# A change to a kernel

A Trainium2 kernel in Tile for eight cores. Each change is traced through the code before it is run; then its result is given, and at the end why.

## The inputs

From the reference program:

~~~python
D_MODEL = 1024
BATCH = 1
SEQ = 512
DEPTH = 2
D_MIX = D_MODEL
SB_HEAD_DIM = 64
SB_HEADS = (D_MIX // 2) // SB_HEAD_DIM
SB_WIDTH = SB_HEADS * SB_HEAD_DIM
SB_BLOCK = 128
GLA_HEADS = 4
GLA_DV = (D_MIX // 2) // GLA_HEADS
GLA_DK = GLA_DV // 2
GLA_K_WIDTH = GLA_HEADS * GLA_DK
GLA_V_WIDTH = GLA_HEADS * GLA_DV
GLA_RANK = 16
GLA_GATE_NORM = 16.0
GLA_CHUNK = 64
D_IN_PROJ = 3 * SB_WIDTH + 2 * GLA_K_WIDTH + 2 * GLA_V_WIDTH + GLA_RANK
N_GROUPS = 4
EXPERTS_PER_GROUP = 8
TOP_K_IN_GROUP = 2
D_EXPERT = 256
N_MOD = 6
EPS = 1e-6
kernel_name = "hybrid_sb_gla_hmoe_adaln"
_drawn_inputs = setup_float32
def setup_float32(seed: int = 0) -> dict:
    key = jax.random.key(0)
    ks = jax.random.split(key, 20)
    f32 = jnp.float32
    nrm = lambda k, shape, s: jax.random.normal(k, shape, f32) * s
    L, D = DEPTH, D_MODEL
    return {
        "x": nrm(ks[0], (BATCH, SEQ, D), 1.0),
        "c": nrm(ks[1], (BATCH, D), 1.0),
        "w_ada": nrm(ks[2], (L, D, N_MOD * D), 0.5 * D ** -0.5),
        "b_ada": nrm(ks[3], (L, N_MOD * D), 0.02),
        "norm_mix": 1.0 + nrm(ks[4], (L, D), 0.02),
        "norm_ffn": 1.0 + nrm(ks[5], (L, D), 0.02),
        "w_in": nrm(ks[6], (L, D, D_IN_PROJ), D ** -0.5),
        "w_gk2": nrm(ks[7], (L, GLA_RANK, GLA_K_WIDTH), GLA_RANK ** -0.5),
        "b_gk": 2.0 + nrm(ks[8], (L, GLA_K_WIDTH), 0.1),
        "q_gain": 1.0 + nrm(ks[9], (L, SB_HEAD_DIM), 0.02),
        "k_gain": 1.0 + nrm(ks[10], (L, SB_HEAD_DIM), 0.02),
        "gla_gain": 1.0 + nrm(ks[11], (L, GLA_DV), 0.02),
        "w_out": nrm(ks[12], (L, D_MIX, D), D_MIX ** -0.5),
        "w_router_grp": nrm(ks[13], (L, D, N_GROUPS), D ** -0.5),
        "b_router_grp": nrm(ks[14], (L, N_GROUPS), 0.01),
        "w_router_exp": nrm(ks[15], (L, D, N_GROUPS * EXPERTS_PER_GROUP), D ** -0.5),
        "b_router_exp": nrm(ks[16], (L, N_GROUPS * EXPERTS_PER_GROUP), 0.01),
        "w_gate": nrm(ks[17], (L, N_GROUPS, EXPERTS_PER_GROUP, D, D_EXPERT), D ** -0.5),
        "w_up": nrm(ks[18], (L, N_GROUPS, EXPERTS_PER_GROUP, D, D_EXPERT), D ** -0.5),
        "w_down": nrm(ks[19], (L, N_GROUPS, EXPERTS_PER_GROUP, D_EXPERT, D), D_EXPERT ** -0.5),
    }
def setup_float32(seed=0):
    import zlib
    import numpy as np
    out = dict(_drawn_inputs(seed))
    spreads = {}
    factors = {'norm_mix': 4.057,
     'norm_ffn': 3.149,
     'b_gk': 3.142,
     'q_gain': 8.0,
     'k_gain': 7.466,
     'gla_gain': 7.547,
     'b_router_grp': 5.635,
     'b_router_exp': 4.292}
    for name, (base, spread) in spreads.items():
        noise = np.random.default_rng([zlib.crc32(name.encode()), seed]).standard_normal(out[name].shape)
        drawn = base * np.exp(spread * noise) if base else spread * noise
        out[name] = __import__('jax').numpy.asarray(drawn.astype(out[name].dtype))
    for name, factor in factors.items():
        out[name] = (out[name] * factor).astype(out[name].dtype)
    return out
def setup_inputs():
    return {k: jnp.asarray(v).astype(jnp.bfloat16) for k, v in setup_float32(0).items()}
~~~

## The kernel

This version passes the check below. Parts that the changes do not touch are left out, as marked.

~~~python
import numpy as np
from concourse import mybir, bass
from concourse.kernels.custom_comms.mesh import (
    tile_mesh_allgather_device,
    tile_mesh_alltoall_device,
)
F32 = mybir.dt.float32
F16 = mybir.dt.float16
BF = mybir.dt.bfloat16
I32 = mybir.dt.int32
ACT = mybir.ActivationFunctionType
OP = mybir.AluOpType
AX = mybir.AxisListType
# ... lines 14 to 17 left out
CAP = 64
# ... lines 19 to 27 left out
def _tables():
    i = np.arange(128)
    a, b = i[:, None], i[None, :]
    same = (a // 64) == (b // 64)
    parts = {
        "ident": (a == b) * 1.0,
# ... lines 34 to 44 left out
        "iota": np.broadcast_to(np.arange(64)[None, :] - BIG, (128, 64)),
# ... lines 46 to 51 left out
def kernel(tc, ins, outs):
    nc = tc.nc
    ve, te, gp, sy = nc.vector, nc.tensor, nc.gpsimd, nc.sync
    tab_np, off = _tables()
    table = nc.inline_tensor(tab_np, name="tables16")
    with tc.sbuf_pool(name="sb", bufs=1) as pool, tc.sbuf_pool(name="wk", bufs=1) as wk, tc.psum_pool(
        name="ps", bufs=8
    ) as pp, tc.manual_schedule(
        engines={mybir.EngineType.PE, mybir.EngineType.Activation, mybir.EngineType.DVE}
    ):
        def ps(dt=F32):
            n = 512 if dt == F32 else 1024
            return pp.tile([128, n], dt, name="ps", tag="ps")
        def after(later, earlier, sync=True):
            cls = mybir.DependencyClass.Sync if sync else mybir.DependencyClass.NoSync
            tc.add_manual_dep(
                later.ins, earlier.ins.name, mybir.DependencyInfo(cls, mybir.DependencyReason.DATA), reason="gate"
            )
        sc = nc.scalar
        act_set = sc.preload_act_table_set
        def warm(n, dep=None):
            p = ps()
            for i in range(n):
                m = te.matmul(p[:], wz[:, 0:128], wz[:], start=True, stop=True)
                if i == 0 and dep is not None:
                    after(m, dep)
        def exchange(pairs):
            with tc.collective(
                replica_groups=GROUPS, shared_outs=[o for o, _, _ in pairs], sems=len(pairs)
            ) as cc:
                inc = [
                    cc.remote_dma_broadcast_einops(o, i, remote_sem=cc.sems[n], **kw)
                    for n, (o, i, kw) in enumerate(pairs)
                ]
                for n, (o, i, kw) in enumerate(pairs):
# ... lines 87 to 94 left out
        cb = pool.tile([128, 1], BF, name="cb")
        sy.dma_start(out=cb[:], in_=ins["c"][0].rearrange("(p o) -> p o", o=1))
        wa = [pool.tile([128, 6144], BF, name=f"wa{l}", tag=f"tW{l}") for l in range(2)]
# ... lines 98 to 100 left out
        T = {k: tab[:, o : o + n] for k, (o, n) in off.items()}
        xb = pool.tile([128, 4, 1024], BF, name="xb", tag="tC")
# ... lines 103 to 105 left out
        vecs = pool.tile([128, 128], BF, name="vecs")
# ... lines 107 to 115 left out
        wo = [None, None]
        wgu = [None, None]
        wd = [None, None]
        gqk = [pool.tile([128, 2, 64], BF, name=f"gqk{l}") for l in range(2)]
        small = [pool.tile([128, 68], BF, name=f"small{l}") for l in range(2)]
        wrf = [pool.tile([128, 8, 36], BF, name=f"wrf{l}") for l in range(2)]
        brr = [pool.tile([1, 36], BF, name=f"brr{l}") for l in range(2)]
        def load_win(l):
            wi[l] = pool.tile([128, 8, 528], BF, name=f"wi{l}", tag="wi")
# ... lines 125 to 143 left out
        def load_small(l):
            s = small[l]
            hh = pid // 2
            gp.memset(s[0:64, 0:64], 0.0)
            sy.dma_start(out=s[0:16, 0:64], in_=ins["w_gk2"][l][:, bass.ds(hh * 64, 64)])
            sy.dma_start(out=s[16:17, 0:64], in_=ins["b_gk"][l : l + 1, bass.ds(hh * 64, 64)])
            sy.dma_start(out=gqk[l][:, 0], in_=ins["q_gain"][l : l + 1, :].to_broadcast([128, 64]))
            sy.dma_start(out=gqk[l][:, 1], in_=ins["k_gain"][l : l + 1, :].to_broadcast([128, 64]))
# ... lines 152 to 163 left out
        def load_wout(l):
            wo[l] = pool.tile([128, 8, 128], BF, name=f"wo{l}", tag="wo")
            for h in range(2):
                sy.dma_start(
                    out=wo[l][h * 64 : h * 64 + 64],
                    in_=ins["w_out"][l][h * 512 : h * 512 + 512, :].rearrange("(r p) c -> p r c", p=64),
                )
        def load_exp(l, gate=None):
            wgu[l] = pool.tile([128, 4, 8, 512], BF, name=f"wgu{l}", tag="wgu")
            wd[l] = pool.tile([128, 4, 2, 1024], BF, name=f"wd{l}", tag="wd")
            for e in range(4):
                for o, nm in ((0, "w_gate"), (256, "w_up")):
# ... lines 176 to 179 left out
                    if gate is not None:
                        after(d, gate)
                d = sy.dma_start(out=wd[l][:, e], in_=ins["w_down"][l, 0, e].rearrange("(k p) f -> p k f", p=128))
                if gate is not None:
                    after(d, gate)
# ... lines 185 to 188 left out
        gp.tensor_copy(idf[:], T["ident"])
        idb = pool.tile([128, 128], BF, name="idb")
        gp.tensor_copy(idb[:], T["ident"])
        tricf = pool.tile([128, 258], F32, name="tricf")
        gp.tensor_copy(tricf[:, 0:128], T["tric"])
        gp.tensor_copy(tricf[:, 128:256], T["suffc"])
        gp.tensor_copy(tricf[:, 256:258], T["chunk"])
        onesf = pool.tile([128, 128], F32, name="onesf")
        gp.memset(onesf[:], 1.0)
        ones16 = pool.tile([128, 128], F16, name="ones16")
        gp.memset(ones16[:], 1.0)
        def rsqrt(out, in_, n, tmp):
            ve.tensor_scalar(tmp, in_, 1.0 / n, EPS, op0=OP.mult, op1=OP.add)
# ... lines 202 to 206 left out
        ve.tensor_scalar(csg[:, 0:1], csg[:, 0:1], 1.0, None, op0=OP.add)
# ... lines 208 to 214 left out
        def gemv(name, jobs, dsts):
            n = len(jobs)
            p = ps()
            for i, (l, j) in enumerate(jobs):
# ... lines 219 to 223 left out
            def send():
                ve.tensor_reduce(
                    mp[:], p[:, 0 : 2 * n].rearrange("p (n t) -> p n t", t=2), axis=AX.X, op=OP.add
                )
                tile_mesh_allgather_device(tc, mg[:], mp[:], "R p f -> S p R f", replica_groups=GROUPS)
            def finish():
                ms = pool.tile([128, n], F32, name=f"ms{name}")
                got = ve.tensor_reduce(ms[:], mg[:].rearrange("p r f -> p f r"), axis=AX.X, op=OP.add)
                o = 0
                for l, j0, j1 in dsts:
                    w = j1 - j0
                    ve.tensor_tensor(mods[:, l, j0:j1], ms[:, o : o + w], vT2[:, l, j0:j1], op=OP.add)
                    o += w
                return got
# ... lines 238 to 240 left out
        pvv = ps(BF)
        te.transpose(pvv[:, 0:128], vecs[:], idb[:])
        ve.tensor_copy(vT[:], pvv[:, 0:128])
        xTb = pool.tile([128, 8, 512], BF, name="xTb", tag="wd")
# ... lines 245 to 248 left out
        for t in range(4):
            p = ps(BF)
# ... lines 251 to 253 left out
        for ts in ((0, 1), (2, 3)):
            for t in ts:
                if t < 2:
                    sqj = wk.tile([128, 1024], BF, name="sqj", tag="f2k", bufs=2)
                    sc.activation(sqj[:], xb[:, t], ACT.Square, accum_out=ss0[:, t : t + 1])
            for t in ts:
                (ve.tensor_copy if t % 2 == 0 else sc.copy)(
                    xTb[:, :, t * 128 : (t + 1) * 128], pxs[t][:].rearrange("p (k n) -> p k n", k=8)
                )
        warm(10)
# ... lines 264 to 266 left out
        def fullgain(dst, l, sc_chunk, nrm):
            ve.scalar_tensor_tensor(
# ... lines 269 to 272 left out
                op0=OP.add,
# ... lines 274 to 276 left out
        after(sy.dma_start(out=wa[0][:, 2048:6144], in_=ins["w_ada"][0][:, 2048:6144]), gotA)
# ... lines 278 to 295 left out
        def shift_copy(sr):
            srt = wk.tile([2, 528], F32, name="sr")
            (ve.tensor_copy if not srn else sc.copy)(srt[:, 0:512], sr[0][0:2, :])
            (ve.tensor_copy if not srn else sc.copy)(srt[:, 512:528], sr[1][0:2, 0:16])
            sr0s.append(srt)
            srn.append(1)
        def shift_bcast():
            sr = sr0s.pop()
            pb_, pc = ps(), ps()
            te.matmul(pb_[:], onesf[0:2, :], sr[:, 0:512], start=True, stop=True)
            te.matmul(pc[:, 0:16], onesf[0:2, :], sr[:, 512:528], start=True, stop=True)
            sc.copy(shw[:, 0:512], pb_[:])
            sc.copy(shw[:, 512:528], pc[:, 0:16])
        sk = pool.tile([128, 8], F32, name="sk")
        sqk = pool.tile([128, 64], F32, name="sqk")
        qk32 = pool.tile([128, 2, 4, 64], F32, name="qk32")
        gate = pool.tile([128, 2, 256], F32, name="gate")
        ggb = []
        ly = [0]
# ... lines 315 to 322 stand in the diff
        lr2 = pool.tile([128, 4, 64], F16, name="lr2")
        gp.memset(lr2[:], 0.0)
        gp.memset(lr2[:, :, 16:17], 1.0)
        def evac1(t, pb, plr, rs):
            ve.scalar_tensor_tensor(
                p1[:, t, 0:512], pb[t][:], rs[:, t : t + 1], shw[:, 0:512], op0=OP.mult, op1=OP.add
            )
            if t < 3:
                evac2(t)
            for h in range(2):
                sc.activation(
                    sqk[:],
# ... lines 335 to 338 left out
        def evac2(t):
            ve.tensor_tensor(qk32[:, 1, t], p1[:, t, 64:128], ggb[ly[0]][:], op=OP.mult)
            ve.tensor_scalar(gate[:, 1, t * 64 : t * 64 + 64], p1[:, t, 192:256], -30.0, None, op0=OP.max)
        def evac_lr(plr, rs):
            for t in range(4):
                ve.scalar_tensor_tensor(
                    lrf[:, t],
                    plr[:, t * 16 : t * 16 + 16],
                    rs[:, t : t + 1],
                    shw[:, 512:528],
                    op0=OP.mult,
                    op1=OP.add,
# ... lines 351 to 361 left out
        xT = pool.tile([128, 512], F32, name="xT")
        ve.tensor_copy(xT[:].unsqueeze(1), xTb[:, bass.ds(pv, 1), :])
        for t in (2, 3):
            sqj = wk.tile([128, 1024], BF, name="sqj", tag="f2k", bufs=2)
# ... lines 366 to 369 left out
        def proj0(k, t):
            for i, h in enumerate((hhi, hlo)):
# ... lines 372 to 393 left out
        warm(8)
        finB = [None]
        own = pool.tile([128, 2, 6], F32, name="own")
        ownG = pool.tile([128, 2, 2], F32, name="ownG")
        cst = pool.tile([128, 2, 36], F32, name="cst")
        wrof = pool.tile([128, 2, 36], BF, name="wrof")
        idb1 = pool.tile([128, 1], BF, name="idb1")
        gp.memset(idb1[:], 1.0)
        sf2 = pool.tile([128, 2, 8, 2], F16, name="sf2")
        def router_const(l):
            p = ps()
            for k in range(8):
                for i in range(2):
                    te.matmul(
                        p[:, 0:36],
                        sf2[:, l, k, i : i + 1].to_broadcast([128, 128]),
# ... lines 410 to 414 left out
            sc.copy(cst[:, l], p[:, 0:36])
# ... lines 416 to 422 left out
        def mods_finish():
            finB[0]()
            fullgain(Gm, 1, 1, 48)
            for l in range(2):
                fullgain(Gf, l, 4, 56)
            for l in range(2):
                ve.tensor_copy(
                    own[:, l, :].unsqueeze(2),
                    mods[:, l].rearrange("p (c d) -> p c d", c=6)[:, :, bass.ds(pv, 1)],
                )
                ve.tensor_copy(ownG[:, l, 0:1], Gm[:, l, bass.ds(pv, 1)])
                ve.tensor_copy(ownG[:, l, 1:2], Gf[:, l, bass.ds(pv, 1)])
            for l in range(2):
                ve.tensor_copy(wrof[:, l], wrf[l][:, bass.ds(pv, 1), :].rearrange("p a b -> p (a b)"))
                ve.tensor_copy(sf2[:, l, :, 0], mods[:, l, 24:32])
# ... lines 438 to 445 stand in the diff
                with tc.For_i(1, 512 // CAP, 1):
                    ve.tensor_scalar(iot[:], iot[:], float(CAP), None, op0=OP.add)
                    with tc.For_i(0, 4, 1) as e:
                        oh = wk.tile([128, 4, CAP], F16, name="ohx", tag="az", bufs=3)
                        ve.tensor_tensor(
                            oh[:],
                            iot[:].unsqueeze(1).to_broadcast([128, 4, CAP]),
                            posm[:]
                            .rearrange("p (t e) -> p t e", t=4)[:, :, bass.ds(e, 1)]
                            .to_broadcast([128, 4, CAP]),
                            op=OP.is_equal,
                        )
                        pw = wk.tile([128, 4, CAP], F16, name="pwx", tag="az", bufs=3)
                        ve.tensor_tensor(
                            pw[:], oh[:], cmb[:, :, bass.ds(e, 1)].to_broadcast([128, 4, CAP]), op=OP.mult
                        )
                        ve.tensor_tensor(
                            oh[:], oh[:], rs[:].unsqueeze(2).to_broadcast([128, 4, CAP]), op=OP.mult
                        )
                        xs = wk.tile([64, 1024], F16, name="xs", tag="yc", bufs=2)
                        for n in range(2):
                            p = ps()
                            for t in range(4):
                                te.matmul(
                                    p[0:64, :],
                                    oh[:, t],
                                    rT[:, 4 * n : 4 * n + 4, t * 128 : (t + 1) * 128],
                                    start=t == 0,
                                    stop=t == 3,
                                )
                            sc.copy(xs[:, n * 512 : (n + 1) * 512], p[0:64, :])
                        p = ps(F16)
                        for k in range(8):
                            te.transpose(
                                p[:, k * 64 : (k + 1) * 64], xs[:, k * 128 : (k + 1) * 128], T["ident"][0:64, 0:64]
                            )
                        xg = wk.tile([128, 8, CAP], F16, name="xgx", tag="az", bufs=3)
                        ve.tensor_tensor(
                            xg[:],
                            p[:, 0:512].rearrange("p (k s) -> p k s", k=8),
                            mods[:, l, 24:32].unsqueeze(2).to_broadcast([128, 8, CAP]),
                            op=OP.add,
# ... lines 488 to 497 left out
                        si = wk.tile([64, 256], F32, name="six", tag="si", bufs=2)
                        ve.tensor_scalar(si[:], p[0:64, 0:256], -30.0, None, op0=OP.max)
                        sc.activation(si[:], si[:], ACT.Exp, scale=-1.0)
                        sc.activation(si[:], si[:], ACT.Ln, bias=1.0)
                        sc.activation(si[:], si[:], ACT.Exp, scale=-1.0)
                        ve.tensor_tensor(si[:], si[:], p[0:64, 0:256], op=OP.mult)
                        act = wk.tile([64, 256], F16, name="actx", tag="act", bufs=2)
                        ve.tensor_tensor(act[:], si[:], p[0:64, 256:512], op=OP.mult)
                        p = ps(F16)
                        for f in range(2):
                            te.transpose(
                                p[:, f * 64 : (f + 1) * 64], act[:, f * 128 : (f + 1) * 128], T["ident"][0:64, 0:64]
                            )
                        aT = wk.tile([128, 2, 64], F16, name="aTx", tag="aT", bufs=2)
                        ve.tensor_copy(aT[:].rearrange("p f s -> p (f s)"), p[:, 0:128])
                        yc = wk.tile([64, 1024], F16, name="ycx", tag="yc", bufs=2)
                        for n in range(2):
                            p = ps()
                            for f in range(2):
                                te.matmul(
                                    p[0:64, :],
                                    aT[:, f],
                                    wd[l][:, bass.ds(e, 1), f, n * 512 : (n + 1) * 512].rearrange(
                                        "p a n -> p (a n)"
                                    ),
                                    start=f == 0,
                                    stop=f == 1,
                                )
                            sc.copy(yc[:, n * 512 : (n + 1) * 512], p[0:64, :])
                        p = ps(F16)
                        for t in range(4):
                            te.transpose(p[0:64, t * 128 : (t + 1) * 128], pw[:, t], T["ident"])
                        pst = wk.tile([64, 512], F16, name="pstx", tag="at16")
# ... lines 531 to 543 stand in the diff
            if l == 1:
                ly[0] = 1
                rs1 = pool.tile([128, 4], F32, name="rs1")
# ... lines 547 to 552 stand in the diff
                plr = ps()
                for t in range(4):
                    for k in range(8):
                        lh = rA[:, t // 2, k, (t % 2) * 128 : (t % 2) * 128 + 128]
                        te.matmul(pb[t][:], lh, wi[1][:, k, 0:512], start=k == 0, stop=k == 7)
                        te.matmul(
                            plr[:, t * 16 : t * 16 + 16],
                            lh,
                            wi[1][:, k, 512:528],
                            start=k == 0,
                            stop=k == 7,
                        )
                    if t < 3:
                        evac1(t, pb, plr, rs1)
                evac1(3, pb, plr, rs1)
                evac_lr(plr, rs1)
                warm(4)
            if l == 0:
                ngains = []
                for i in range(2):
# ... lines 573 to 581 stand in the diff
            split_lr()
            evac2(3)
            pl = ps(F16)
            for t in range(4):
                te.transpose(pl[0:64, t * 128 : (t + 1) * 128], lr2[:, t], T["ident"])
            lrT = wk.tile([64, 512], F16, name="lrT")
            sc.copy(lrT[:], pl[0:64, 0:512])
            U = gate
            gr = p1[:, :, 192:256]
            rkv = rk[:].rearrange("p (t h) -> p t h", h=2)
            qn, kn = qk32[:, 0], qk32[:, 1]
            if l == 0:
                K2 = wk.tile([128, 4, 128], F16, name="K2")
                Q2 = wk.tile([128, 4, 192], F16, name="Q2")
                ve.tensor_tensor(kn, kn, rkv[:, :, 1:2].to_broadcast([128, 4, 64]), op=OP.mult)
                sc.copy(K2[:, :, 0:64], kn)
                ve.tensor_tensor(qn, p1[:, :, 0:64], rkv[:, :, 0:1].to_broadcast([128, 4, 64]), op=OP.mult)
                sc.copy(Q2[:, :, 0:64], qn)
                ve.tensor_tensor(K2[:, :, 64:128], kn, K2[:, :, 0:64], op=OP.subtract)
                gp.tensor_copy(Q2[:, :, 64:128], Q2[:, :, 0:64])
                ve.tensor_tensor(Q2[:, :, 128:192], qn, Q2[:, :, 0:64], op=OP.subtract)
            else:
                qkn = wk.tile([128, 4, 128], F16, name="qkn")
                ve.tensor_tensor(
                    qkn[:, :, 64:128], kn, rkv[:, :, 1:2].to_broadcast([128, 4, 64]), op=OP.mult
                )
                ve.tensor_tensor(
                    qkn[:, :, 0:64], p1[:, :, 0:64], rkv[:, :, 0:1].to_broadcast([128, 4, 64]), op=OP.mult
                )
            if l == 0:
                warm(2)
            pg = ps()
            for t in range(4):
                te.matmul(
                    pg[:, t * 64 : (t + 1) * 64],
                    lrT[:, t * 128 : (t + 1) * 128],
                    small[l][0:64, 0:64],
# ... lines 619 to 624 left out
            if l == 0:
                warm(2)
            pq, pk = ps(F16), ps(F16)
            if l == 0:
                for t in range(4):
                    te.transpose(pk[:, t * 128 : (t + 1) * 128], K2[:, t], T["ident"])
                for t in range(4):
                    te.transpose(pq[:, t * 128 : (t + 1) * 128], Q2[:, t, 0:128], T["ident"])
                for t in range(4):
                    te.transpose(pq[0:64, 512 + t * 128 : 512 + (t + 1) * 128], Q2[:, t, 128:192], T["ident"])
# ... lines 635 to 638 left out
                sc.copy(qT[0:64, 512:1024], pq[0:64, 512:1024])
            else:
                for t in range(4):
                    te.transpose(pk[0:64, t * 128 : (t + 1) * 128], qkn[:, t, 64:128], T["ident"])
                for t in range(4):
                    te.transpose(pq[0:64, t * 128 : (t + 1) * 128], qkn[:, t, 0:64], T["ident"])
                ve.tensor_copy(kT[0:64, :], pk[0:64, 0:512])
                ve.tensor_copy(qT[0:64, 0:512], pq[0:64, 0:512])
            warm(4)
            lg = wk.tile([128, 256], DT, name=f"lg{l}", tag="lg")
            ve.scalar_tensor_tensor(lg[:], U[:, 0], -1.0, pg[:, 0:256], op0=OP.mult, op1=OP.min)
            tA_, tB_, tC_ = (
                (tricf[:, 0:128], tricf[:, 128:256], tricf[:, 256:258])
                if l == 0
                else (T["tric"], T["suffc"], T["chunk"])
# ... lines 654 to 669 left out
            def clamp(i):
                n = banks[i][0]
                az = wk.tile([128, 512], F32, name="az", tag="az", bufs=3)
# ... lines 673 to 685 left out
            def spmax_b(i):
# ... lines 687 to 689 left out
                ve.tensor_tensor(
                    dg, dg, T["mdiag"].unsqueeze(1).to_broadcast([128, len(parts), 128]), op=OP.mult
# ... lines 692 to 695 left out
            def suffix(i, mid=None):
                n, parts = banks[i]
                s = ps()
                for kb, o in parts:
                    te.matmul(s[:, o : o + 512 - kb * 128], T["negtri"], sps[kb], start=True, stop=kb == 3)
                    for k2 in range(kb + 1, 4):
                        te.matmul(
                            s[:, o + (k2 - kb) * 128 : o + 512 - kb * 128],
                            T["negone"],
                            sps[k2],
                            start=False,
                            stop=k2 == 3,
# ... lines 708 to 710 left out
                if mid is not None:
                    mid()
                dg = w[:].rearrange("p (a b) -> p a b", a=2)[:, 0 : len(parts), 0:128]
                ve.tensor_tensor(
                    dg, dg, T["mincl"].unsqueeze(1).to_broadcast([128, len(parts), 128]), op=OP.mult
# ... lines 716 to 729 left out
            e13 = wk.tile([128, 512], F32, name="e13", tag="f2k", bufs=2)
# ... lines 731 to 744 left out
            gp.tensor_tensor(v3(kw[:]), p1[:, :, 320:384], v3(e13[:, 256:512]), op=OP.mult)
            if l == 0:
# ... lines 747 to 749 left out
                gp.tensor_copy(vhl[:, 0], v32)
                gp.tensor_tensor(vhl[:, 1], v32, vhl[:, 0], op=OP.subtract)
                vts = [lambda t: vhl[:, 0, t], lambda t: vhl[:, 1, t]]
            else:
                gv = wk.tile([128, 4, 128], F16, name="gv")
                gp.tensor_copy(gv[:], p1[:, :, 384:512])
                v16 = wk.tile([128, 4, 64], F16, name="v16")
                gp.tensor_copy(v16[:], p1[:, :, 128:192])
# ... lines 758 to 764 left out
            qdT = wk.tile([64, 512], F32, name="qdT")
            kiT = wk.tile([64, 512], F32, name="kiT")
            sc.copy(qdT[:], pqd[0:64, :])
            softplus(1)
            ve.tensor_copy(kiT[:], pki[0:64, :])
            if l == 0:
                qdm = qdT
            else:
                qdm = wk.tile([64, 512], F16, name="qdm")
                gp.tensor_copy(qdm[:], qdT[:])
# ... lines 775 to 786 left out
            for t in range(4):
                te.matmul(
                    psc[:, t * 128 : (t + 1) * 128],
                    kiT[:, t * 128 : (t + 1) * 128],
                    qdT[:, t * 128 : (t + 1) * 128],
# ... lines 792 to 799 left out
            gp.tensor_tensor(v3(U[:, 1]), v3(U[:, 1]), gr, op=OP.mult)
            pdu = ps()
            for t in range(4):
                ops_ = [(T["diff"], v(t)) for v in vts]
                if t:
                    ops_ += [(T["carry"], v(t - 1)) for v in vts]
                for n, (a_, b_) in enumerate(ops_):
# ... lines 807 to 813 left out
            for n in range(1, 8):
# ... lines 815 to 819 left out
                else:
                    ve.scalar_tensor_tensor(
                        st[:], sts[m][:], dec[:, m : m + 1], kvp, op0=OP.mult, op1=OP.add
# ... lines 823 to 832 left out
                if n == 2:
                    ve.tensor_tensor(
                        scT[:],
                        psc[:].rearrange("p (t n) -> p t n", t=4),
                        T["mgla"].unsqueeze(1).to_broadcast([128, 4, 128]),
# ... lines 838 to 840 left out
            sc.copy(du[:, 0].rearrange("p t d -> p (t d)"), pdu[:, 0:256])
# ... lines 842 to 880 left out
            def obps(t):
                ve.scalar_tensor_tensor(
                    ob_[:, t, 64:128],
# ... lines 884 to 893 left out
            for t in range(4):
                for n, v in enumerate(vts):
                    te.matmul(
                        po[0:64, t * 128 : (t + 1) * 128],
                        v(t),
                        T["ident"],
# ... lines 900 to 914 left out
            for t in (0, 1):
                te.transpose(pot[:, t * 128 : (t + 1) * 128], ob_[:, t], idn)
            for n in range(len(vts)):
                po_add(n, 0)
            for t in (2, 3):
                te.transpose(pot[:, t * 128 : (t + 1) * 128], ob_[:, t], idn)
            chi = pool.tile([128, 512], F16, name="chi")
            sc.copy(chi[0:64, :], po[0:64, :])
            if l == 0:
                sc.activation(chi[64:128, :], pot[64:128, 0:512], ACT.Copy, scale=ngain[64:128, :])
            else:
                ve.tensor_scalar(chi[64:128, :], pot[64:128, 0:512], ngain[64:128, :], None, op0=OP.mult)
            srcs = [chi]
            if l == 0:
                clo = pool.tile([128, 512], F16, name="clo")
                ve.tensor_tensor(clo[0:64, :], po[0:64, :], chi[0:64, :], op=OP.subtract)
                ve.scalar_tensor_tensor(
                    clo[64:128, :],
                    pot[64:128, :],
                    ngain[64:128, :],
# ... lines 935 to 937 left out
                )
                srcs.append(clo)
            rc = [
                pool.tile([128, 2, 8, 256], F16, name=f"rc{i}", tag="t" + "AB"[i])
                for i in range(len(srcs))
            ]
            exchange(
                [
                    (rc[i][:, h], srcs[i][:, h * 256 : h * 256 + 256], AG)
                    for h in range(2)
                    for i in range(len(srcs))
                ]
# ... lines 950 to 990 stand in the diff
            rT = pool.tile([128, 8, 512], F16, name="rT", tag="tC")
            exchange([(stg[:, h], sts_[:, h], AG) for h in range(2)] + [(rT[:], at16[:], AG)])
            router_const(l)
            if l == 0:
                srp = shift_rows(1)
            lgt = wk.tile([128, 4, 37], F32, name="lgt")
            for h in range(2):
                red = ve.tensor_reduce(
                    lgt[:, 2 * h : 2 * h + 2].rearrange("p t f -> p (t f)"),
                    stg[:, h].rearrange("p r f -> p f r"),
                    axis=AX.X,
                    op=OP.add,
                )
            rs = wk.tile([128, 4], F32, name="rs")
            rst = wk.tile([128, 4], F32, name="rst")
            rsqrt(rs[:], lgt[:, :, 36], 1024.0, rst[:])
            warm(7, red)
# ... lines 1008 to 1010 left out
            ve.tensor_tensor(
                lo[:], lgt[:, :, 0:36], rs[:].unsqueeze(2).to_broadcast([128, 4, 36]), op=OP.mult
            )
            ve.tensor_tensor(lo[:], lo[:], cst[:, l].unsqueeze(1).to_broadcast([128, 4, 36]), op=OP.add)
# ... lines 1015 to 1017 left out
            gmb = gm[:].unsqueeze(2).to_broadcast([128, 4, 4])
            ve.tensor_tensor(pen[:], lo[:, :, 0:4], gmb, op=OP.is_lt)
            em = wk.tile([128, 4, 32], F32, name="em")
            ve.scalar_tensor_tensor(
                em[:].rearrange("p t (g e) -> p t g e", g=4),
                pen[:].unsqueeze(3).to_broadcast([128, 4, 4, 8]),
# ... lines 1024 to 1026 left out
                op1=OP.add,
# ... lines 1028 to 1034 left out
            ve.tensor_tensor(
                mk16[:], emo[:], m8[:, :, 1].unsqueeze(2).to_broadcast([128, 4, 4]), op=OP.is_ge
            )
            ppos = ps()
            te.matmul(
                ppos[:, 0:16], T["pretri"], mk16[:].rearrange("p t e -> p (t e)"), start=True, stop=False
            )
            for t in range(3):
                te.matmul(
                    ppos[:, (t + 1) * 4 : 16],
                    ones16[:],
                    mk16[:, t : t + 1, :].to_broadcast([128, 3 - t, 4]),
                    start=False,
# ... lines 1048 to 1054 stand in the diff
                -BIG,
                ppos[:, 0:16],
                op0=OP.mult,
                op1=OP.add,
# ... lines 1059 to 1073 stand in the diff
            )
            dm = wk.tile([128, 4], F32, name="dm")
            ve.tensor_tensor(dm[:], m8[:, :, 1], m8[:, :, 0], op=OP.subtract)
            gd = wk.tile([128, 4, 4], F32, name="gd")
            ve.tensor_tensor(gd[:], lo[:, :, 0:4], gmb, op=OP.subtract)
            ge = wk.tile([128, 4, 4], F32, name="ge")
            sc.activation(ge[:], gd[:], ACT.Exp)
            sc.activation(dm[:], dm[:], ACT.Exp)
            sc.activation(cmb[:], cmb[:], ACT.Exp)
            gs = wk.tile([128, 4], F32, name="gs")
            ve.tensor_reduce(gs[:], ge[:], axis=AX.X, op=OP.add)
            ve.tensor_scalar(dm[:], dm[:], 1.0, None, op0=OP.add)
# ... lines 1086 to 1088 left out
            ve.tensor_tensor(cmb[:], cmb[:], cw[:].unsqueeze(2).to_broadcast([128, 4, 4]), op=OP.mult)
            ve.reciprocal(rst[:], rs[:])
            cmr = wk.tile([128, 4, 4], F32, name="cmr")
            ve.tensor_tensor(cmr[:], cmb[:], rst[:].unsqueeze(2).to_broadcast([128, 4, 4]), op=OP.mult)
            xg = pool.tile([128, 8, 256], F16, name="xg", tag="tB")
            pgs = [ps() for _ in range(4)]
            for t in range(4):
                for k in range(8):
                    te.matmul(
                        pgs[k // 2][:, (k % 2) * 256 : (k % 2) * 256 + 256],
                        rT[:, k, t * 128 : (t + 1) * 128],
                        oh[:, 4 * t : 4 * t + 4].rearrange("p e s -> p (e s)"),
# ... lines 1101 to 1103 left out
            for k in range(8):
                p = pgs[k // 2][:, (k % 2) * 256 : (k % 2) * 256 + 256]
                if k in (0, 1, 4, 5):
                    ve.tensor_scalar(xg[:, k], p, mods[:, l, 24 + k : 25 + k], None, op0=OP.add)
# ... lines 1108 to 1116 left out
            PW = wk.tile([128, 16, CAP], F16, name="PW", tag="az", bufs=3)
            ve.tensor_tensor(
                PW[:],
                oh[:],
                cmr[:].rearrange("p t e -> p (t e)").unsqueeze(2).to_broadcast([128, 16, CAP]),
# ... lines 1122 to 1124 left out
            ycs = []
            acts16 = []
            def gate_up(pr, k0, k1, p):
                for k in range(k0, k1):
                    for h in range(2):
                        e = 2 * pr + h
                        te.matmul(
                            p[h * 64 : h * 64 + 64, :],
                            xg[:, k, e * 64 : (e + 1) * 64],
                            wgu[l][:, e, k],
                            start=k == 0,
                            stop=k == 7,
                        )
            def swiglu(p):
                si = wk.tile([128, 256], F32, name="si", bufs=2)
                sc.activation(si[:], p[:, 0:256], ACT.Silu)
                act = wk.tile([128, 256], F16, name="act", bufs=2)
                ve.tensor_tensor(act[:], si[:], p[:, 256:512], op=OP.mult)
                return act
            def act_t(act):
                pt = ps(F16)
                for f in range(2):
                    te.transpose(pt[:, f * 128 : (f + 1) * 128], act[:, f * 128 : (f + 1) * 128], T["ident"])
                aT = wk.tile([128, 2, 128], F16, name="aT", bufs=2)
                ve.tensor_copy(aT[:].rearrange("p f s -> p (f s)"), pt[:, 0:256])
                return aT
            def down(pr, aT):
                yc = wk.tile([128, 1024], F16, name="yc", bufs=2)
                for n in range(2):
                    p = ps()
                    for f in range(2):
                        for h in range(2):
                            te.matmul(
                                p[h * 64 : h * 64 + 64, :],
                                aT[:, f, h * 64 : (h + 1) * 64],
                                wd[l][:, 2 * pr + h, f, n * 512 : (n + 1) * 512],
                                start=f == 0,
                                stop=f == 1,
                            )
                    (sc.copy if n == 0 else ve.tensor_copy)(yc[:, n * 512 : (n + 1) * 512], p[:])
                ycs.append(yc)
            pga, pgb = ps(), ps()
            gate_up(0, 0, 8, pga)
            cnt = nc.values_load(
                cni[0:1, 0:1],
                min_val=0,
# ... lines 1171 to 1176 stand in the diff
                for t in range(4):
                    te.transpose(
                        p[:, t * 128 : (t + 1) * 128],
                        PW[:, 4 * t + 2 * p2 : 4 * t + 2 * p2 + 2].rearrange("p e s -> p (e s)"),
                        T["ident"],
                    )
# ... lines 1183 to 1208 stand in the diff
                for h in range(2):
                    cc.wait_inc(cc.sems[h], inc[h], acquire=[yrecv[:, h]])
            if l == 0:
                act_set("natural_log_exp_and_others")
                shift_bcast()
                rA = pool.tile([128, 2, 8, 256], F16, name="rA", tag="tB")
# ... lines 1215 to 1221 stand in the diff
                xo16 = pool.tile([128, 512], BF, name="xo16", tag="a16m")
                pf = [ps(BF), ps(BF)]
                xf = pool.tile([128, 4, 128], BF, name="xf")
                ro_ = pool.tile([128, 4, 8, 128], BF, name="ro_", tag="tC")
                outs_ = [ro_[:, 2 * h : 2 * h + 2] for h in range(2)]
            with tc.collective(replica_groups=GROUPS, shared_outs=outs_, sems=len(outs_)) as cc:
                inc = []
                for h in range(2):
                    hs = slice(h * 256, h * 256 + 256)
                    p = ps()
                    for k in range(8):
                        te.matmul(p[:, 0:256], T["ident"], yrecv[:, h, k], start=k == 0, stop=k == 7)
                    ve.scalar_tensor_tensor(
                        (xT if l == 0 else xo16)[:, hs],
                        p[:, 0:256],
                        own[:, l, 5:6],
                        xT[:, hs],
                        op0=OP.mult,
                        op1=OP.add,
                    )
                    if l == 0:
                        ve.tensor_scalar(a16m[:, hs], xT[:, hs], ownG[:, 1, 0:1], None, op0=OP.mult)
                        sc.activation(x2[:, hs], xT[:, hs], ACT.Square)
                        inc.append(
                            cc.remote_dma_broadcast_einops(rA[:, h], a16m[:, hs], remote_sem=cc.sems[h], **AG)
                        )
                    else:
# ... lines 1249 to 1254 left out
                        last = sc.copy(
                            xf[:, 2 * h : 2 * h + 2].rearrange("p t d -> p (t d)"), pf[h][:, 0:256]
                        )
                        inc.append(
                            cc.remote_dma_broadcast_einops(
                                ro_[:, 2 * h : 2 * h + 2],
                                xf[:, 2 * h : 2 * h + 2],
                                remote_sem=cc.sems[h],
                                repeat="R p t d -> S p t R d",
                            )
                        )
                if l == 0:
                    for t in range(4):
# ... lines 1268 to 1274 stand in the diff
                    ve.tensor_copy(ssp[:], pss[:, 0:4])
                    inc.append(cc.remote_dma_broadcast_einops(ssg[:], ssp[:], remote_sem=cc.sems[2], **AG))
                for n, o in enumerate(outs_):
                    cc.wait_inc(cc.sems[n], inc[n], acquire=[o])
            if l == 1:
                for h in range(2):
                    st_ = sy.dma_start(
                        out=outs[0][0, h * 256 : h * 256 + 256].rearrange("(t p) d -> p t d", p=128),
                        in_=ro_[:, 2 * h : 2 * h + 2].rearrange("p t r d -> p t (r d)"),
                    )
                    if h == 0:
                        after(st_, last)
~~~

## The check

Each version is built for the chip and then run in the instruction-level simulator with its race detector on. The run must end, and the outputs must be finite and agree with the reference within bounds. A version can fail by a data race, a semaphore race, a deadlock, NaN or inf, wrong values, a read of memory that it has not written, or a refusal by the build. The simulator fills memory that was never written with NaN and refuses most reads of bytes that still belong to an earlier tile. Tile gives a tile its slot at its first write; tiles of one tag take their slots in the order in which the code first writes them, while other ready work may be reordered; a deadlock over slots is found when the kernel is built.

## Change 1, to the kernel above

~~~diff
--- before.py
+++ after.py
@@ -315,8 +315,10 @@
         for l in range(2):
             g_ = pool.tile([128, 64], F32, name=f"ggb{l}")
             ggb.append(g_)
-        def gains(l):
-            gp.tensor_scalar(ggb[l][:], gqk[l][:, 0], 0.125, None, op0=OP.mult)
+        def gains(l, gate=None):
+            g0 = gp.tensor_scalar(ggb[l][:], gqk[l][:, 0], 0.125, None, op0=OP.mult)
+            if gate is not None:
+                after(g0, gate)
             gp.tensor_tensor(ggb[l][:], ggb[l][:], gqk[l][:, 1], op=OP.mult)
         gains(0)
         lrf = pool.tile([128, 4, 16], F32, name="lrf")
@@ -438,8 +440,7 @@
                 ve.tensor_tensor(sf2[:, l, :, 1], mods[:, l, 24:32], sf2[:, l, :, 0], op=OP.subtract)
             load_win(1)
             load_small(1)
-            gains(1)
-        def overflow(l, cnt, posm, cmb, rs, rT, ysend):
+        def overflow(l, h, cnt, posm, cmb, rs, rT, ysend):
             with tc.If(cnt > CAP, preferred_fallthrough_block=False):
                 iot = wk.tile([128, CAP], F16, name="iot")
                 ve.tensor_copy(iot[:], T["iota"])
@@ -531,13 +532,14 @@
                         sc.copy(pst[:], p[0:64, 0:512])
                         for k in range(8):
                             p = ps()
-                            te.matmul(p[:], yc[:, k * 128 : (k + 1) * 128], pst[:], start=True, stop=True)
-                            ve.tensor_tensor(
-                                ysend[:, :, k],
-                                ysend[:, :, k],
-                                p[:].rearrange("p (h n) -> p h n", h=2),
-                                op=OP.add,
+                            te.matmul(
+                                p[:, 0:256],
+                                yc[:, k * 128 : (k + 1) * 128],
+                                pst[:, h * 256 : h * 256 + 256],
+                                start=True,
+                                stop=True,
                             )
+                            ve.tensor_tensor(ysend[:, h, k], ysend[:, h, k], p[:, 0:256], op=OP.add)
         for l in range(2):
             DT = F32 if l == 0 else F16
             idn = idf[:] if l == 0 else T["ident"]
@@ -547,6 +549,7 @@
                 ss = pool.tile([128, 4], F32, name="ss1")
                 got = ve.tensor_reduce(ss[:], ssg[:].rearrange("p r f -> p f r"), axis=AX.X, op=OP.add)
                 rsqrt(rs1[:], ss[:], 1024.0, ss[:])
+                gains(1, got)
                 load_exp(1, got)
                 load_wout(1)
                 pb = [ps() for t in range(4)]
@@ -573,9 +576,12 @@
                     ng_ = pool.tile([128, 1], F32, name=f"ngain{i}")
                     ngains.append(ng_)
             ob_ = pool.tile([128, 4, 128], DT, name=f"obp{l}", tag="obp")
-            gp.memset(ob_[:], 0.0)
+            m_ = gp.memset(ob_[:], 0.0)
             ngain = ngains[l]
-            gp.tensor_copy(ngain[64:128, :], small[l][64:128, 66:67])
+            g_ = gp.tensor_copy(ngain[64:128, :], small[l][64:128, 66:67])
+            if l == 1:
+                after(m_, got)
+                after(g_, got)
             v3 = lambda a: a.rearrange("p (t d) -> p t d", t=4)
             rk = wk.tile([128, 8], F32, name="rk")
             rsqrt(rk[:], sk[:], 64.0, sk[:])
@@ -950,41 +956,53 @@
             )
             if l == 0:
                 mods_finish()
-            warm(16)
+            warm(16 if l == 0 else 10)
             alo = wk.tile([128, 512], F16, name="alo")
             x2 = wk.tile([128, 512], BF, name="x2b")
             a16 = wk.tile([128, 512], F16, name="a16")
             sts_ = wk.tile([128, 2, 74], F32, name="sts_")
             at16 = wk.tile([128, 512], F16, name="at16")
             pat = ps(F16)
-            for h in range(2):
+            pys = [ps(), ps()]
+            def outproj(h, i):
+                for k in range(8):
+                    te.matmul(
+                        pys[h][:, 0:256],
+                        wo[l][:, k],
+                        rc[i][:, h, k],
+                        start=i == 0 and k == 0,
+                        stop=i == len(rc) - 1 and k == 7,
+                    )
+            def update(h):
                 hs = slice(h * 256, h * 256 + 256)
-                py = ps()
-                for i, r_ in enumerate(rc):
-                    for k in range(8):
-                        te.matmul(
-                            py[:, 0:256],
-                            wo[l][:, k],
-                            r_[:, h, k],
-                            start=i == 0 and k == 0,
-                            stop=i == len(rc) - 1 and k == 7,
-                        )
                 ve.scalar_tensor_tensor(
-                    xT[:, hs], py[:, 0:256], own[:, l, 2:3], xT[:, hs], op0=OP.mult, op1=OP.add
+                    xT[:, hs], pys[h][:, 0:256], own[:, l, 2:3], xT[:, hs], op0=OP.mult, op1=OP.add
                 )
                 ve.tensor_scalar(a16[:, hs], xT[:, hs], ownG[:, l, 1:2], None, op0=OP.mult)
                 sc.activation(x2[:, hs], xT[:, hs], ACT.Square)
                 ve.scalar_tensor_tensor(
                     alo[:, hs], xT[:, hs], ownG[:, l, 1:2], a16[:, hs], op0=OP.mult, op1=OP.subtract
                 )
+            def stat(h):
                 pst = ps()
                 for j in range(2):
                     sl = slice((2 * h + j) * 128, (2 * h + j + 1) * 128)
                     te.matmul(pst[:, j * 37 : j * 37 + 36], a16[:, sl], wrof[:, l], start=True, stop=False)
+                    te.matmul(pst[:, j * 37 + 36 : j * 37 + 37], x2[:, sl], idb1[:], start=True, stop=True)
                     te.matmul(pst[:, j * 37 : j * 37 + 36], alo[:, sl], wrof[:, l], start=False, stop=True)
-                    te.matmul(pst[:, j * 37 + 36 : j * 37 + 37], x2[:, sl], idb1[:], start=True, stop=True)
                 ve.tensor_copy(sts_[:, h], pst[:, 0:74])
-            for t in range(4):
+            for i in range(len(rc)):
+                outproj(0, i)
+            update(0)
+            outproj(1, 0)
+            stat(0)
+            if len(rc) > 1:
+                outproj(1, 1)
+            update(1)
+            for t in (0, 1):
+                te.transpose(pat[:, t * 128 : (t + 1) * 128], a16[:, t * 128 : (t + 1) * 128], T["ident"])
+            stat(1)
+            for t in (2, 3):
                 te.transpose(pat[:, t * 128 : (t + 1) * 128], a16[:, t * 128 : (t + 1) * 128], T["ident"])
             sc.copy(at16[:], pat[:, 0:512])
             stg = pool.tile([128, 2, 8, 74], F32, name="stg", tag="tA")
@@ -1048,7 +1066,7 @@
                     stop=t == 2,
                 )
             warm(3)
-            posm = wk.tile([128, 16], F32, name="posm")
+            posm = wk.tile([128, 16], F16, name="posm")
             ve.scalar_tensor_tensor(
                 posm[:],
                 mk16[:].rearrange("p t e -> p (t e)"),
@@ -1059,15 +1077,14 @@
             )
             oh = wk.tile([128, 16, CAP], F16, name="oh", tag="az", bufs=3)
             for t in range(4):
-                for e in range(4):
-                    ve.tensor_scalar(
-                        oh[:, 4 * t + e],
-                        T["iota"],
-                        posm[:, 4 * t + e : 4 * t + e + 1],
-                        rs[:, t : t + 1],
-                        op0=OP.is_equal,
-                        op1=OP.mult,
-                    )
+                o_ = oh[:, 4 * t : 4 * t + 4]
+                ve.tensor_tensor(
+                    o_,
+                    T["iota"].unsqueeze(1).to_broadcast([128, 4, CAP]),
+                    posm[:, 4 * t : 4 * t + 4].unsqueeze(2).to_broadcast([128, 4, CAP]),
+                    op=OP.is_equal,
+                )
+                ve.tensor_scalar(o_, o_, rs[:, t : t + 1], None, op0=OP.mult)
             cmb = wk.tile([128, 4, 4], F32, name="cmb")
             ve.tensor_tensor(
                 cmb[:], emo[:], m8[:, :, 0].unsqueeze(2).to_broadcast([128, 4, 4]), op=OP.subtract
@@ -1171,6 +1188,7 @@
                 max_val=512,
             )
             act0 = swiglu(pga)
+            gate_up(1, 0, 4, pgb)
             PS = []
             for p2 in range(2):
                 p = ps(F16)
@@ -1183,26 +1201,32 @@
                 s_ = pool.tile([128, 512], F16, name=f"PS{p2}")
                 sc.copy(s_[:], p[:, 0:512])
                 PS.append(s_)
-            gate_up(1, 0, 5, pgb)
             aT0 = act_t(act0)
-            gate_up(1, 5, 8, pgb)
+            gate_up(1, 4, 8, pgb)
             act1 = swiglu(pgb)
             down(0, aT0)
             aT1 = act_t(act1)
             down(1, aT1)
             yrecv = pool.tile([128, 2, 8, 256], F16, name="yrecv", tag="tW1")
             ysend = pool.tile([128, 2, 8, 256], F16, name="ysend", tag="tW0")
-            for k in range(8):
-                p = ps()
-                for pr in range(2):
-                    te.matmul(p[:], ycs[pr][:, k * 128 : (k + 1) * 128], PS[pr][:], start=pr == 0, stop=pr == 1)
-                (sc.copy if k % 2 else ve.tensor_copy)(
-                    ysend[:, :, k], p[:].rearrange("p (h n) -> p h n", h=2)
-                )
-            overflow(l, cnt, posm, cmb, rs, rT, ysend)
             with tc.collective(replica_groups=GROUPS, shared_outs=[yrecv[:, h] for h in range(2)], sems=2) as cc:
                 inc = []
                 for h in range(2):
+                    for k2 in range(4):
+                        p = ps()
+                        for k in (2 * k2, 2 * k2 + 1):
+                            for pr in range(2):
+                                te.matmul(
+                                    p[:, (k % 2) * 256 : (k % 2) * 256 + 256],
+                                    ycs[pr][:, k * 128 : (k + 1) * 128],
+                                    PS[pr][:, h * 256 : h * 256 + 256],
+                                    start=pr == 0,
+                                    stop=pr == 1,
+                                )
+                        (sc.copy if k2 % 2 else ve.tensor_copy)(
+                            ysend[:, h, 2 * k2 : 2 * k2 + 2].rearrange("p k n -> p (k n)"), p[:]
+                        )
+                    overflow(l, h, cnt, posm, cmb, rs, rT, ysend)
                     inc.append(
                         cc.remote_dma_broadcast_einops(yrecv[:, h], ysend[:, h], remote_sem=cc.sems[h], **A2A)
                     )
@@ -1215,7 +1239,7 @@
                 a16m = pool.tile([128, 512], F16, name="a16m")
                 ssg = pool.tile([128, 8, 4], F32, name="ssg")
                 ssp = pool.tile([128, 4], F32, name="ssp")
-                x2 = wk.tile([128, 512], F32, name="x2", tag="f2k", bufs=2)
+                x2 = wk.tile([128, 512], BF, name="x2b")
                 pss = ps()
                 outs_ = [rA[:, 0], rA[:, 1], ssg[:]]
             else:
@@ -1268,7 +1292,7 @@
                         te.matmul(
                             pss[:, t : t + 1],
                             x2[:, t * 128 : (t + 1) * 128],
-                            onesf[:, 0:1],
+                            idb1[:],
                             start=True,
                             stop=True,
                         )
~~~

### Trace

1. Hunks in order.
- `gains(l, gate=None)`: optional edge on a GpSimd instruction. `gains(1)` leaves `mods_finish` for layer 1, after `got`.
- `overflow` takes `h`, and its last matmul writes 256 columns and adds into `ysend[:, h, k]`.
- `m_`, `g_`: GpSimd instructions gated on `got` in layer 1.
- Output projection: banks `pys[0]`, `pys[1]`, helpers `outproj`, `update`, `stat`, transposes split in pairs. In `stat`, the `x2` matmul now precedes the `alo` matmul.
- `posm` becomes F16. `oh` is built by four `tensor_tensor` compares and four scalings.
- `gate_up` splits at 4. The combine matmuls and `overflow` move into the collective, per half.
- `x2` of the layer end becomes BF, name `x2b`, with `idb1` as moving operand.

2. `gains(1, got)`: who writes `gqk[1]` before it? `load_small(1)` issues both DMAs within `mods_finish`, called in layer 0. Readers of `ggb[1]` are `evac2` with `ly[0]` equal to 1, traced after the new call. `got` is assigned by the `ve.tensor_reduce` on `ssg` just above, so the name exists. Tile tracks the write of `ggb[1]` before its read.

3. `after(m_, got)` and `after(g_, got)` sit under `if l == 1`, where `got` was bound in the same trip. In layer 0 neither name is needed. The GpSimd operands are SBUF tiles `ob_`, `ngain`, `small`. The producer `got` depends on layer 0's data only, so no cycle arises.

4. Output projection banks. Layer 0 has `rc` of length 2. Order: `outproj(0,0)` starts `pys[0]` at k=0; `outproj(0,1)` ends it at i=1, k=7. `update(0)` reads it. `outproj(1,0)` starts `pys[1]`; `stat(0)` writes its own `pst`; `outproj(1,1)` continues `pys[1]` with `start` False. Could `stat(0)` clear the open group in `pys[1]`? The tiles are separate 2 KiB slots, each one bank, so no clear reaches it. Layer 1 has `rc` of length 1: start at k=0, stop at k=7. Slots live: two `pys`, two `pst`, `pat`, five of eight.

5. `stat(h)` by hand, h=0, j=0, one bank `pst`:
 `te.matmul(pst[:, j * 37 : j * 37 + 36], a16[:, sl], wrof[:, l], start=True, stop=False)` clears the bank's written bits, writes columns 0 to 35 and sets their bits.
 `te.matmul(pst[:, j * 37 + 36 : j * 37 + 37], x2[:, sl], idb1[:], start=True, stop=True)` comes next, with column 36 as output. Does its `start=True` spare columns 0 to 35? The Trainium skill's PSUM page states that the zero region of such a matmul is the whole 2 KiB bank times the quadrants written, whichever columns it writes. The output covers all 128 partitions, so all four quadrants. The bits of columns 0 to 35 become clear while their data stays. Column 36 gets its sum.
 `te.matmul(pst[:, j * 37 : j * 37 + 36], alo[:, sl], wrof[:, l], start=False, stop=True)` finds clear bits and overwrites. The `a16` product in columns 0 to 35 is lost.

6. Does j=1 repair it? Columns 37 to 72 start and clear the bank again, column 73 starts and clears, `alo` overwrites 37 to 72. No later matmul touches columns 0 to 35. TensorE writes land in issue order, and the three matmuls of each j overlap on the bank, so no reordering is needed for the loss. Should the scheduler move `x2` elsewhere? The block is a `manual_schedule` for PE, so the code order holds. The former order put `x2` after `alo`, with the open group already closed, which lost nothing since completed data is not erased by a clear of bits.

7. Consequence. `ve.tensor_copy(sts_[:, h], pst[:, 0:74])` ships 36 logits per token made of `alo` alone. `alo` is xT times gain minus its F16 rounding, so roughly 2^-11 of `a16` or less. After the gather, `lgt` sums eight tiny partials, `lo` multiplies by `rs` and adds `cst`, which does not depend on the token. All tokens therefore have nearly equal logits, choosing nearly the same group and experts with nearly the same weights. Everything is finite: exponent inputs are differences of finite numbers, and column 36, the sum of squares, is intact, so `rs` is right. The values differ from the reference grossly, in both layers.

8. Could the wrong routing fail earlier otherwise? Counts on a favoured group's cores can rise towards 512, so `overflow` runs with `cnt > CAP`. Its loop `For_i(1, 512 // CAP, 1)` covers slots 64 to 511 and the main path the first 64, so a full count is handled. Inputs `posm`, `cmb`, `rs`, `rT` are written beforehand. Per half, `pst[:, h * 256 : h * 256 + 256]` matches `ysend[:, h, k]`, 256 columns each. The earlier half's broadcast reads `ysend[:, 0]` while half 1 writes `ysend[:, 1]`, disjoint bytes.

9. `posm` F16: it holds integer positions shifted by `BIG`. `T["iota"]` and `iot` carry the same shift in the F16 table; the value of `BIG` lies in an omitted line, so exactness at high positions is not settled here. The compare is SBUF with SBUF, both over all partitions, so the start quadrants agree. The in-place `tensor_scalar` by `rs` uses the same pattern for input and output.

10. Combine, h=0, k2=0: k=0 pr=0 starts columns 0 to 255, pr=1 ends; then k=1 pr=0 clears bits but the first group is complete, so its data stands. k2=3 covers k=6 and 7. The copy fills `ysend[:, h, 2*k2 : 2*k2+2]`, 512 elements, so eight copies per collective cover the tile. Here each group closes before the next `start`, unlike in `stat`.

11. `gate_up(1, 0, 4)` leaves `pgb` open while transposes write other banks; `gate_up(1, 4, 8)` resumes with `start` False. The two h outputs sit at partitions 0 and 64, different quadrants. `x2b` at the layer end has the same shape and dtype as its predecessor, last read in `stat(1)`; `idb1` is set to one beforehand, and each `pss` column is a single closed group. A `tc.If` inside `tc.collective` is new; the printed lines show nothing that forbids it, and the Trainium skill does not say.

12. Weighing. On a chip, by the PSUM page, the lost `a16` product in `stat` is certain on every schedule, on all cores, in both layers, and raises no error by itself. The other places close or stay open only on unseen lines. The forecast is that the run ends with finite outputs that disagree with the reference because routing is wrong.

Verdict before the run: it gives wrong values (chance of passing: 4 in 100).

### Result

The version deadlocked.

~~~text
concourse.bass_interp.DeadlockException: Deadlock detected!
Tile xs_1401 (needed by I-1368, BassTileConditionalBlock from kernel.py::444) is waiting for a slot of tag 'yc' of pool 'wk' (bufs=2); all of that tag's slots are held by yc_1309, yc_1327.
If the tiles on a line above must be live at the same time, raise bufs= for their tag or give some of them another tag.
Core 0, ins I-1487, InstRemoteDMABroadcastHostgenTriggerAnt from kernel.py::1231 deadlocked waiting for instruction I-1483, InstTensorTensor from kernel.py::542 to complete in instruction I-1487
Core 0, ins I-1487, InstRemoteDMABroadcastHostgenTriggerAnt from kernel.py::1231 deadlocked waiting for instruction I-1465, InstTensorTensor from kernel.py::542 to complete in instruction I-1487
Core 0, ins I-1489, InstMatmult from kernel.py::1219 deadlocked waiting for instruction I-
~~~

## Trying a fix

The message says that `xs`, first written inside the `tc.If` at line 444, waits for tag `yc`, whose two slots `yc_1309` and `yc_1327` hold. Those are the two tiles of `ycs`. The change put `overflow(l, h, ...)` between the halves' combine matmuls, so at h=0 both are still needed by the h=1 matmuls at line 1219, queued behind the block's work. The broadcast at line 1231 waits for the add at line 542; the last line is cut. `xs` and `ycx` need slots free between the halves. Tag `f2k` has two slots of the same 2 KiB per partition, so no space is added, and the early send survives. The bit clearing of step 5 is a second fault in the same version; the patch lets `alo` close its group before `x2` starts.

~~~diff
--- before.py
+++ after.py
@@ -464,5 +464,5 @@
                             oh[:], oh[:], rs[:].unsqueeze(2).to_broadcast([128, 4, CAP]), op=OP.mult
                         )
-                        xs = wk.tile([64, 1024], F16, name="xs", tag="yc", bufs=2)
+                        xs = wk.tile([64, 1024], F16, name="xs", tag="f2k", bufs=2)
                         for n in range(2):
                             p = ps()
@@ -512,5 +512,5 @@
                         aT = wk.tile([128, 2, 64], F16, name="aTx", tag="aT", bufs=2)
                         ve.tensor_copy(aT[:].rearrange("p f s -> p (f s)"), p[:, 0:128])
-                        yc = wk.tile([64, 1024], F16, name="ycx", tag="yc", bufs=2)
+                        yc = wk.tile([64, 1024], F16, name="ycx", tag="f2k", bufs=2)
                         for n in range(2):
                             p = ps()
@@ -989,6 +989,6 @@
                     sl = slice((2 * h + j) * 128, (2 * h + j + 1) * 128)
                     te.matmul(pst[:, j * 37 : j * 37 + 36], a16[:, sl], wrof[:, l], start=True, stop=False)
+                    te.matmul(pst[:, j * 37 : j * 37 + 36], alo[:, sl], wrof[:, l], start=False, stop=True)
                     te.matmul(pst[:, j * 37 + 36 : j * 37 + 37], x2[:, sl], idb1[:], start=True, stop=True)
-                    te.matmul(pst[:, j * 37 : j * 37 + 36], alo[:, sl], wrof[:, l], start=False, stop=True)
                 ve.tensor_copy(sts_[:, h], pst[:, 0:74])
             for i in range(len(rc)):
~~~

The block no longer asks for a slot that `ycs` holds, and the printed `f2k` tiles, `sqj` and `e13`, are dead by then, so both slots should be free. The slot size stays 2048 bytes. The `stat` order restores the sum of `a16` and `alo`. The remaining risks are an `f2k` tile living in a left-out line, the two conditionals inside the collective, and the F16 `posm`, whose exactness rests on `BIG`. None looks likely to fail. Chance of passing: 77 in 100.

The patched version passed the check.

The passing run confirms that the patch cures the slot fault; the patched version was not run on a chip. It adds no needless order and keeps the send per half, giving up only the new place of the `x2` matmul in `stat`. That swap was never run alone, so the run does not prove it necessary. That no left-out line holds an `f2k` tile across the block was a guess, which the pass supports.

## Why change 1 failed

The rule comes from the code and the message: a slot of a tag is free only after the last access of the tile that holds it, and an `If` block is scheduled as one unit. Before the change, all eight k trips read `ycs` ahead of the single `overflow` call. The second rule is the zero region's: a `start=True` matmul must not write to a quadrant of a bank between the matmuls of a group that is open in that bank and quadrant. Groups in different quadrants of one bank, as in `gate_up`, do not disturb each other.

On a chip. The build stops while the instructions are being ordered, so no program exists and nothing reaches a chip.

The trace in hindsight. Step 8 went wrong. It followed `overflow` into the half loop and checked operands and disjoint `ysend` bytes, but listed no tags. It assumed that the block could get its tiles at the new place, although `ycs[pr][:, k * 128 : (k + 1) * 128]` was still to be read at h=1.

Step 12's claim that the other places close or rest on unseen lines was therefore false, and so was its forecast that the run ends with finite outputs. Of the moved block, step 11 asked only whether a `tc.If` may stand inside the collective.

Steps 5 to 7 hold by the PSUM page of the Trainium skill: a start clears the written bits of the whole bank, so `alo` would overwrite the `a16` product. That consequence was not run, because the build stopped first. The patched version lacks it: `alo` closes its group before the `x2` matmul starts.

To carry over. When a block of code, conditional or not, moves ahead of later reads of a tile, list every tag that the block allocates and count the slots still held by tiles read after it. A fault in values ranks behind a slot cycle, which stops the build first.
